# A change to a kernel

A Trainium2 kernel in Tile. Each change is traced through the code before it is run; then its result is given, and at the end why.

## The inputs

From the reference program:

~~~python
D_MODEL = 1024
BATCH = 1
SEQ = 512
DEPTH = 1
PLE_DIM = 256
RMS_EPS = 1e-6
ROPE_THETA = 10000.0
RET_HEADS = 8
RET_DK = D_MODEL // RET_HEADS
RET_DV = 2 * RET_DK
RET_CHUNK = 128
RET_QK_W = RET_HEADS * RET_DK
RET_V_W = RET_HEADS * RET_DV
NSA_HEADS = 16
NSA_GROUPS = 2
NSA_HPG = NSA_HEADS // NSA_GROUPS
NSA_DH = 64
NSA_Q_W = NSA_HEADS * NSA_DH
NSA_KV_W = NSA_GROUPS * NSA_DH
NSA_GATE_W = 3 * NSA_HEADS
CMP_LEN = 32
CMP_STRIDE = 16
CMP_HIDDEN = 256
SEL_BLOCK = 64
SEL_TOPN = 8
WINDOW = 512
NSA_QBLOCK = 64
FORCE_SCORE = 1e6
NEG_INF = -1e30
MLP_HIDDEN = 4 * D_MODEL
IN_SPLITS = [RET_QK_W, RET_QK_W, RET_V_W, RET_V_W, NSA_Q_W] + [NSA_KV_W] * 6 + [NSA_GATE_W]
D_IN = sum(IN_SPLITS)
kernel_name = "hybrid_retention_nsa_gated_block"
_drawn_inputs = setup_inputs
def setup_inputs(seed: int = 0) -> dict:
    key = jax.random.key(seed)
    ks = jax.random.split(key, 24)
    nrm = lambda k, shape, fan_in: jax.random.normal(k, shape, jnp.float32) * (fan_in ** -0.5)
    gain = lambda k, shape: 1.0 + 0.02 * jax.random.normal(k, shape, jnp.float32)
    L = DEPTH
    offs = jax.random.randint(ks[2], (BATCH, 1), 0, 1024, dtype=jnp.int32)
    return {
        "x": jax.random.normal(ks[0], (BATCH, SEQ, D_MODEL), jnp.float32),
        "p": jax.random.normal(ks[1], (DEPTH, BATCH, SEQ, PLE_DIM), jnp.float32),
        "positions": offs + jnp.arange(SEQ, dtype=jnp.int32)[None, :],
        "norm_mix_g": gain(ks[3], (L, D_MODEL)),
        "w_in": nrm(ks[4], (L, D_MODEL, D_IN), D_MODEL),
        "ret_gn_g": gain(ks[5], (L, RET_V_W)),
        "w_ret_o": nrm(ks[6], (L, RET_V_W, D_MODEL), RET_V_W),
        "cmp_pe_k": 0.1 * jax.random.normal(ks[7], (L, CMP_LEN, NSA_DH), jnp.float32),
        "cmp_k_w1": nrm(ks[8], (L, CMP_LEN * NSA_DH, CMP_HIDDEN), CMP_LEN * NSA_DH),
        "cmp_k_w2": nrm(ks[9], (L, CMP_HIDDEN, NSA_DH), CMP_HIDDEN),
        "cmp_pe_v": 0.1 * jax.random.normal(ks[10], (L, CMP_LEN, NSA_DH), jnp.float32),
        "cmp_v_w1": nrm(ks[11], (L, CMP_LEN * NSA_DH, CMP_HIDDEN), CMP_LEN * NSA_DH),
        "cmp_v_w2": nrm(ks[12], (L, CMP_HIDDEN, NSA_DH), CMP_HIDDEN),
        "w_nsa_o": nrm(ks[13], (L, NSA_Q_W, D_MODEL), NSA_Q_W),
        "w_merge_gate": nrm(ks[14], (L, D_MODEL, 2 * D_MODEL), D_MODEL),
        "w_out": nrm(ks[15], (L, D_MODEL, D_MODEL), D_MODEL),
        "norm_mlp_g": gain(ks[16], (L, D_MODEL)),
        "w_mlp_up": nrm(ks[17], (L, D_MODEL, MLP_HIDDEN), D_MODEL),
        "w_mlp_down": nrm(ks[18], (L, MLP_HIDDEN, D_MODEL), MLP_HIDDEN),
        "norm_ple_g": gain(ks[19], (L, D_MODEL)),
        "w_ple_gate": nrm(ks[20], (L, D_MODEL, D_MODEL), D_MODEL),
        "w_ple_proj": nrm(ks[21], (L, PLE_DIM, D_MODEL), PLE_DIM),
        "norm_final_g": gain(ks[22], (D_MODEL,)),
    }
def setup_inputs(seed=0):
    import zlib
    import numpy as np
    out = dict(_drawn_inputs(seed))
    spreads = {}
    factors = {'norm_mix_g': 4.362,
     'ret_gn_g': 8.0,
     'cmp_pe_k': 22.559,
     'cmp_pe_v': 30.16,
     'norm_mlp_g': 12.611,
     'norm_ple_g': 200.0,
     'norm_final_g': 22.487,
     'w_ple_gate': 21.688,
     'p': 8.0,
     'w_ple_proj': 8.0}
    for name, (base, spread) in spreads.items():
        noise = np.random.default_rng([zlib.crc32(name.encode()), seed]).standard_normal(out[name].shape)
        drawn = base * np.exp(spread * noise) if base else spread * noise
        out[name] = __import__('jax').numpy.asarray(drawn.astype(out[name].dtype))
    for name, factor in factors.items():
        out[name] = (out[name] * factor).astype(out[name].dtype)
    return out
~~~

## The kernel

This version passes the check below. Parts that the changes do not touch are left out, as marked.

~~~python
from contextlib import ExitStack
import numpy as np
import concourse.bass as bass
import concourse.tile as tile
from concourse import mybir
F32 = mybir.dt.float32
F32R = mybir.dt.float32r
I32 = mybir.dt.int32
AF = mybir.ActivationFunctionType
ALU = mybir.AluOpType
AX = mybir.AxisListType
PSUM = bass.MemoryType.PSUM
P = 128
S = 512
D = 1024
KT = D // P
NH = 8
NQ = 4
# ... lines 19 to 29 left out
C_COLS = 294
G_MIX, G_MLP, G_PLE, G_GN = 0, 8, 16, 24
class Piece:
    def __init__(self, src, n=1024, width=512, keep=None, mark=0):
# ... lines 34 to 39 stand in the diff
                w = self.n // len(self.src)
                sp.dma_start(self.raw[:, i * w : (i + 1) * w], x)
        else:
            sp.dma_start(self.raw, self.src)
    def parts(self, c0=0, c1=None):
        return [(self, i) for i in range(c0 // self.width, -(-(c1 or self.n) // self.width))] if self.width else [(self, 0)]
    def cols(self, c0, c1):
        i = c0 // self.width
        c = slice(c0 - i * self.width, c1 - i * self.width)
        return self.hi[i][:, c], self.lo[i][:, c]
class Item:
    def __init__(self, cost, pe=None, post=None, parts=(), look=None, apart=False, eager=False):
        self.cost, self.pe, self.post, self.parts = cost, pe, post, tuple(parts)
        self.apart = apart
        self.eager = eager
        self.look = (4 - len(self.parts) if self.parts else 0) if look is None else look
# ... lines 56 to 67 left out
class Op:
    def __init__(self, eng, cost, fn, deps=(), prio=0.0, take=(), give=()):
        self.eng, self.cost, self.fn, self.deps, self.prio = eng, cost, fn, [d for d in deps if d], prio
        self.take, self.give = tuple(take), tuple(give)
        self.end = None
def arrange(ops, rings):
# ... lines 74 to 76 left out
    slot, out = {}, []
    ops = list(ops)
    while ops:
# ... lines 80 to 98 left out
        t, _, i = best
# ... lines 100 to 111 left out
def _layer_kernel(ctx, tc, a, out):
    nc = tc.nc
    pe, act, dve, pool, sp = nc.tensor, nc.scalar, nc.vector, nc.gpsimd, nc.sync
    ctx.enter_context(tc.manual_schedule())
    open_pools = {}
    P_ = {}
    def open_(name, **kw):
        g = tc.tile_pool(name=name, reuse_waits="tile", **kw)
        P_[name] = g.__enter__()
# ... lines 121 to 126 left out
    wp = open_("wp", bufs=2)
    sm = open_("sm", bufs=2)
    dram = open_("dram", bufs=1, space=bass.MemoryType.DRAM)
    psp = open_("psp", bufs=1, space=PSUM)
    def bank(tag, shape=(P, S)):
        return psp.tile(list(shape), F32, tag=tag, name="ps_" + tag, bufs={"s": 2, "t": 2}.get(tag, 1))
    psp.tile([P, 2 * S], F32, tag="s", name="ps_s", bufs=2)
    order, pieces_ = [], []
    deferred = []
    done, issued = set(), [0]
    def issue(p):
        if p.keep:
            if p.raw is None:
                p.raw = P_[p.keep].tile([P, p.n], F32, name=f"raw_{p.keep}_{p.mark}")
                p.load(sp)
        elif p.raw is None:
            assert pieces_[issued[0]] is p
            issued[0] += 1
            p.raw = wp.tile([P, p.n], F32, tag="raw", name="raw", bufs=3)
            p.load(sp)
    def split(n, low=True, eng=dve):
        split_part(*order[n], low, eng)
# ... lines 149 to 154 stand in the diff
            return
        issue(p)
        if not p.width:
            return
        c = slice(i * p.width, min((i + 1) * p.width, p.n))
        if i not in p.hi:
            p.hi[i] = part_tile(p, i, c, "hi")
            act.activation(p.hi[i], p.raw[:, c], AF.Copy)
        if low and i not in p.lo:
            p.lo[i] = part_tile(p, i, c, "lo")
            eng.tensor_tensor(p.lo[i], p.raw[:, c], p.hi[i].bitcast(F32), op=ALU.subtract)
# ... lines 166 to 171 left out
    def defer(fn):
        deferred.append(fn)
    def run(items):
        for it in items:
            order.extend(it.parts)
        for p, _ in order:
            if p not in pieces_ and not p.keep:
                pieces_.append(p)
        n = 0
# ... lines 181 to 187 stand in the diff
            for p, _ in it.parts:
                if not p.width and not p.keep:
                    used(p)
            if it.post and it.eager:
                it.post()
# ... lines 193 to 199 stand in the diff
                    fn()
            if it.post and not it.eager:
                it.post()
    def mm3(ps, sh, sl, mh, ml, first, last, again=False):
        pe.matmul(ps, sh, mh, start=first, stop=False, skip_group_check=again)
        pe.matmul(ps, sh, ml, start=False, stop=False, skip_group_check=again)
        pe.matmul(ps, sl, mh, start=False, stop=last, skip_group_check=again)
    def dense(tag, pieces, xs, post, nsub=2, off=0):
        st = {}
        get, nk = xs
        mats = [(pieces[(k + off) // 8], (k + off) % 8 * P, k) for k in range(nk)]
        its, seen = [], set()
        for part in np.array_split(np.arange(nk), nsub):
# ... lines 213 to 219 left out
            def go(mine=mine):
# ... lines 221 to 228 left out
    def rsqrt(v, n, tag, eng=dve):
# ... lines 230 to 240 left out
        eng.tensor_tensor(q, y, y, op=ALU.mult)
        eng.tensor_tensor(q, q, v, op=ALU.mult)
        eng.tensor_scalar(r, q, 0.375, -1.25, op0=ALU.mult, op1=ALU.add)
        eng.tensor_tensor(r, r, q, op=ALU.mult)
        then(y, r, 1.875, ALU.add, y)
        eng.tensor_tensor(q, y, y, op=ALU.mult)
# ... lines 247 to 249 left out
    def parts(pool_, t, tag, name, late=False, **kw):
        hi = pool_.tile(list(t.shape), F32R, tag=tag + "h", name=name + "h", **kw)
        lo = pool_.tile(list(t.shape), F32R, tag=tag + "l", name=name + "l", **kw)
        act.activation(hi, t, AF.Copy)
        low = lambda: dve.tensor_tensor(lo, t, hi.bitcast(F32), op=ALU.subtract)
        if late:
            defer(low)
        else:
            low()
        return hi, lo
    T = {"blk": {}}
# ... lines 261 to 263 left out
    ident_r = const.tile([P, P], F32R, name="ident_r")
    mask_r = const.tile([P, 256], F32R, name="mask_r")
    ones = const.tile([P, 2], F32, name="ones")
# ... lines 267 to 280 stand in the diff
            for t in range(NQ):
                for i, acc in enumerate(accs):
                    pe.matmul(ps[:, 2 * t : 2 * t + 2], T[acc][:, t * P : (t + 1) * P], ones[:, 0:2], start=i == 0, stop=i == len(accs) - 1)
            T["ss"] = ps
        def after():
            v = sm.tile([P, NQ], F32, tag=tag + "v", name="v")
            dve.tensor_scalar(v, T["ss"][:, 0 : 2 * NQ].rearrange("p (t o) -> p t o", o=2)[:, :, 0], 1.0 / D, EPS, op0=ALU.mult, op1=ALU.add)
            T[tag] = rsqrt(v, NQ, tag)
        return Item(0.3, sums, after)
    def over_partitions(tag, dst, where="t"):
        def go():
# ... lines 292 to 295 left out
    items = []
    add = items.append
    def tables():
        H = S // 2
# ... lines 300 to 319 left out
        def ends(n, name, cs, o):
            ang, kk, _ = T["tb"]
# ... lines 322 to 372 left out
        T["acc"] = ap.tile([P, S], F32, name="acc")
# ... lines 374 to 379 left out
        sq = T["acc"] if k == 0 else P_["a0"].tile([P, S], F32, tag="sq", name="sq", bufs=2)
        act.activation(sq, T["xT"][:, k, :], AF.Square)
        if k:
            dve.tensor_tensor(T["acc"], T["acc"], sq, op=ALU.add)
# ... lines 384 to 392 left out
            def post(nh=nh, t=t):
                if (nh, t) == (1, 2):
                    make_h(0)
                if nh == 0 and t < 2:
                    for k in ((4, 5), (7,))[t]:
                        square_x(k)
                sb = P_["a0"].tile([P, S], F32, tag="pps", name="pp_sb", bufs=8)
                if nh == 0 and t % 2:
                    dve.tensor_scalar_mul(sb, T["pp"], 0.5)
                else:
                    act.activation(sb, T["pp"], AF.Copy, scale=0.5)
                sp.dma_start(pp_dram[:, t, nh * S : (nh + 1) * S], sb)
# ... lines 405 to 413 left out
            t = T["ht", k] = P_["a0"].tile([P, S], F32, tag="ht", name="ht", bufs=3)
# ... lines 415 to 423 left out
    def rope_nsa(ps, scale=1.0, add=True):
        t1 = P_["nx"].tile([P, S], F32, tag="nr1", name="nr1")
        t2 = P_["nx"].tile([P, S], F32, tag="nr2", name="nr2")
# ... lines 427 to 431 left out
        pool.tensor_tensor(t1, t1, t2, op=ALU.add)
# ... lines 433 to 443 left out
        add(Item(0, None, lambda k=k: make_h(k + 2) if k + 2 <= KT else None))
        def go(k=k):
# ... lines 446 to 453 left out
        n1 = open_("n1", bufs=1)
# ... lines 455 to 469 left out
        p.raw = T["o_ret"][:, 2 * c : 2 * c + 2, :].rearrange("p a b -> p (a b)")
# ... lines 471 to 489 left out
        t1 = rope_nsa(ps)
# ... lines 491 to 497 left out
        def post(ps):
            t1 = rope_nsa(ps, 0.125)
            defer(lambda: take(t1))
# ... lines 501 to 519 left out
        its = []
# ... lines 521 to 529 left out
            def post(c2=c2):
                if i == 1:
                    load_cmp(0, 2 * c2)
                    load_cmp(0, 2 * c2 + 1)
                if c2 == 0:
                    return
                n1 = P_["n1"]
                pc = st["pcs"] = n1.tile([64, 256], F32, tag="pcs", name="pcs")
                act.activation(pc[0:62], st["pc"][64:126, 0:256], AF.Copy)
                dve.tensor_tensor(pc[0:62], pc[0:62], st["pc"][0:62, 0:256], op=ALU.add)
                pc = pc[0:62]
                sq = st["sq"] = n1.tile([64, 256], F32, tag="gl1", name="gl1")
                act.activation(sq[0:62], pc, AF.Square)
                dve.tensor_scalar(sq[0:62], sq[0:62], 0.044715, 1.0, op0=ALU.mult, op1=ALU.add)
                dve.tensor_tensor(sq[0:62], sq[0:62], pc, op=ALU.mult)
# ... lines 545 to 556 left out
            st["ht"] = P_["n1"].tile([P, 2, 64], F32, tag="ht", name="ht")
            dve.tensor_copy(st["ht"][:, :, 0:62], st["pt"][:, :, 0:62])
# ... lines 559 to 594 left out
        def post(ps):
            rw = P_["rw"]
            t1 = rw.tile([P, S], F32, tag="t1", name="rope1")
            t2 = rw.tile([P, S], F32, tag="t2", name="rope2")
            cos, sin = T["cos_r"], T["sin_r"]
            dve.tensor_tensor(t1, ps, cos, op=ALU.mult)
            dve.tensor_tensor(t2[0:64], ps[64:128], sin[64:128], op=ALU.mult)
            dve.tensor_tensor(t2[64:128], ps[0:64], sin[0:64], op=ALU.mult)
            dve.tensor_tensor(t1, t1, t2, op=ALU.add)
            R[h][which] = parts(rw, t1, "r" + which, "r" + which, late=True)
        return post
    def head_dense(h):
        its = []
# ... lines 608 to 628 left out
        for k2 in range(4):
            def go(k2=k2):
# ... lines 631 to 644 left out
    def head_core(h):
        r = R[h]
        r["in"] = []
        its = []
        def inner(m2):
            def go():
# ... lines 651 to 656 left out
            def post():
                for i in range(2):
                    mb = 2 * m2 + i
                    n = S - mb * P
                    t = P_["rw"].tile([P, S], F32, tag="t4", name="inn", bufs=2)
                    dve.tensor_tensor(t[:, :n], r["pi"][i][:, :n], r["dec"][:, :n], op=ALU.mult)
                    r["in"].append(parts(P_["rw"], t[:, :n], f"in{mb}", "in", late=True))
            return Item(0.8, go, post)
        its += [inner(0), inner(1)]
        def go():
            po = r["po"] = bank("s", (P, NQ, 256))
            vh, vl = r["v"]
            for nb in range(NQ):
                for mb in range(nb + 1):
                    ih, il = r["in"][mb]
                    c = slice((nb - mb) * P, (nb - mb + 1) * P)
                    mm3(po[:, nb, :], ih[:, c], il[:, c], vh[:, mb, :], vl[:, mb, :], mb == 0, mb == nb)
        def post():
            po = r["po"]
            mv = sm.tile([P, NQ, 2], F32, tag="mv", name="mv")
            bs = sm.tile([P, NQ, 6], F32, tag="bs", name="bs")
            for nb in range(NQ):
                dve.bn_stats(bs[:, nb, :], po[:, nb, :])
            for nb in range(NQ):
# ... lines 681 to 687 stand in the diff
                    dve.tensor_scalar(on[:, nb, :], po[:, nb, :], mv[:, nb, 0:1], rs[:, nb : nb + 1], op0=ALU.subtract, op1=ALU.mult)
            defer(normed)
        its.append(Item(3.3, go, post))
# ... lines 691 to 706 left out
        its.append(Item(0.9, turn, gated, eager=h == NH - 1))
        return its
    def ret_out(pr):
        its = []
        for n2 in range(KT // 2):
            p = Piece(a["w_ret_o"][pr, n2])
            for i in range(2):
                n = 2 * n2 + i
                def post(ps, n=n):
                    o = T["o_ret"][:, n, :]
                    if pr == 0:
                        act.activation(o, ps, AF.Copy)
                    else:
                        dve.tensor_tensor(o, ps, o, op=ALU.add)
                its += dense("dv"[i], [p], (lambda: R[2 * pr]["ret"] + R[2 * pr + 1]["ret"], 4), post, 1, off=4 * i)
        return its
    def mixed(dense_items, core_items, at=(2, 4, 5, 8)):
        o, core, n = [], dict(zip(at, core_items)), 0
        for it in dense_items:
            o.append(it)
            if it.cost > 2:
                n += 1
                if n in core:
                    o.append(core.pop(n))
        return o + list(core.values())
    d0 = head_dense(0)
    sil0, g0, v0, qk0 = d0[0], d0[1:5], d0[5:9], d0[9:13]
    c1, c0 = compress(1), compress(0)
    tb = table_items
    block_items = lambda i: [Item(0, None, lambda g=g: blocks(i, (g,))) for g in range(2)]
    b1, b0 = block_items(1), block_items(0)
# ... lines 738 to 744 stand in the diff
            o.append(it)
            while n < len(steps) * (i + 1) // len(its):
                o.append(Item(0, None, steps[n]))
# ... lines 748 to 754 stand in the diff
        if h % 2 == 0:
            items += ret_out(h // 2 - 1)
    q_cat = [None] * 4
    def q_rope(quad, pr, ps):
        st = {}
        def turn():
            st["t"], st["t2"] = rope_nsa(ps(), add=False)
        def both():
            pool.tensor_tensor(st["t"], st["t"], st["t2"], op=ALU.add)
# ... lines 764 to 776 left out
    def q_items(i, tag):
        def post(ps):
            turn, both, hi, lo = q_rope(i // 2, i % 2, lambda: ps)
            turn()
            both()
            defer(lambda: (hi(), lo()))
# ... lines 783 to 796 left out
    class Unit:
        def __init__(self, quad, qt):
            self.quad, self.qt, self.g = quad, qt, quad // 2
            self.qs = slice(qt * P, (qt + 1) * P)
            self.nk = (qt + 1) * P
            self.blocks = [(kb, br) for kb in range(qt + 1) for br in range(2)]
            if qt == 3:
                self.spans, self.base = [(0, 512, 32), (512, 1024, 544)], 0
            else:
                self.spans, self.base = [(224, 512, 0)] + ([(512, 512 + 256 * qt, 288)] if qt else []), 256
            self.t, self.pt = {}, {}
# ... lines 808 to 947 left out
    def fill_ops(p, prio, post):
# ... lines 949 to 953 left out
        raw = op("dma", 3.5, None, take=["raw"])
# ... lines 955 to 959 left out
        for k, it in enumerate(dense("d", [p], hs, lambda ps: st.update(ps=ps), 8)):
            i = k // 4
            last = op("pe", 0.65, it, [los[i], last], take=["d"] * (k == 0), give=[("hi", his[i]), ("lo", los[i])] * (k % 4 == 3))
            if k == 0:
                first = last
        post(op, lambda: st["ps"], last, first)
        return out
    def gate_ret(n, prio):
        o = lambda: T["o_ret"][:, n, :]
        def post(op, ps, last, first):
            th = op("act", 0.48, lambda: act.activation(ps(), ps(), AF.Tanh, scale=0.5), [last])
            op("dve", 0.66, lambda: dve.scalar_tensor_tensor(o(), ps(), 1.0, o(), op0=ALU.add, op1=ALU.mult), [th], give=[("d", first)])
        return fill_ops(Piece(a["w_merge_gate"][n]), prio, post)
    th = {}
    def gate_nsa(n, prio):
# ... lines 975 to 977 left out
        def post(op, ps, last, first):
            op("act", 0.48, lambda: tanh(ps), [last], give=[("d", first)])
# ... lines 980 to 982 left out
    def q_fill(i, prio):
        quad, pr = i // 2, i % 2
        def post(op, ps, last, first):
            rope, both, hi, lo = q_rope(quad, pr, ps)
            r = op("dve", 2.0, rope, [last], take=["nr"], give=[("d", first)])
            x = op("pool", 1.25, both, [r])
            h = op("act", 1.04, hi, [x], take=["q"] * (pr == 0))
            if pr == 0:
                q_taken[quad] = h
            q_done[quad].append(op("pool", 2.46, lo, [h], give=[("nr", r)]))
# ... lines 993 to 996 left out
    fill += [q_fill(4 + n, at) for n, at in enumerate((-1.5, 4.5, 4.5, 8.5))]
    for quad in (0, 1):
        q_taken[quad] = Op("dma", 0.0, None, take=["q"])
    ops = [q_taken[0], q_taken[1]] + sum(fill, [])
    scored, turned = {}, None
    for i, u in enumerate(units):
        mine, s_, turned = u.ops(i, q_done[u.quad], turned)
        ops += mine
        scored.setdefault(u.quad, []).extend(s_)
    for quad, s_ in scored.items():
        ops.append(Op("dma", 0.0, None, s_, give=[("q", q_taken[quad])]))
# ... lines 1008 to 1014 stand in the diff
        elif op.fn:
# ... lines 1016 to 1021 stand in the diff
        T["nsa_p"] = []
        open_("mp", bufs=1)
        open_("np", bufs=1)
# ... lines 1025 to 1034 left out
    def gate_items(n):
        def post(ps):
            th[n] = P_["mw"].tile([P, S], F32, tag="th", name="th", bufs=3 + 2)
            act.activation(th[n], ps, AF.Tanh, scale=0.5)
# ... lines 1039 to 1050 left out
    for q, it in enumerate(gate_items(3) + gate_items(3 + 1)):
# ... lines 1052 to 1056 left out
    def out_start():
        close("mw", "np", "th", "nf", "nx", "h")
        xp = open_("xp", bufs=1, side="right")
        T["x1"] = [xp.tile([P, S], F32, name=f"x1_{n}") for n in range(KT)]
        T["rb2"] = xp.tile([P, S], F32, name="rb2")
        T["gt"] = {}
        for k in range(KT // 2):
            for i in range(4):
                T["gt"][i, k] = [xp.tile([P, S], F32R, tag=f"gt{x}{i}{k}", name="gt") for x in "hl"]
        T["gf32"] = {}
        open_("gp", bufs=1)
# ... lines 1068 to 1080 stand in the diff
        else:
            defer(lambda: dve.scalar_tensor_tensor(lo, v, sign, hi.bitcast(F32), op0=ALU.mult, op1=ALU.subtract))
    def combined(n, g):
        x = T["x1"][n]
        H = S // 2
        k = n % 4
        if n < 4:
            t = T["gf32"][k] = P_["gp"].tile([P, S], F32, name=f"gf{k}")
            act.activation(t, x, AF.Copy, scale=gains[:, g + n : g + n + 1])
            taken("x00", k, t[:, :H])
# ... lines 1091 to 1096 left out
        t = P_["ew"].tile([P, S], F32, tag="t1", name="gf")
        act.activation(t, x, AF.Copy, scale=gains[:, g + n : g + n + 1])
        t0, d = T["gf32"][k], T["gd", k]
        taken("x10", k, t[:, :H])
        taken("x11", k, t[:, H:])
        pool.tensor_tensor(d, d, t[:, H:], op=ALU.add)
        pool.tensor_tensor(t0[:, H:], t[:, H:], t0[:, H:], op=ALU.subtract)
        pool.tensor_tensor(t0[:, :H], d, t[:, :H], op=ALU.subtract)
        def rest():
            taken("t2", k, d, -1.0)
# ... lines 1107 to 1126 stand in the diff
        def load_x(n=n):
            T["xs", n] = P_["ew"].tile([P, S], F32, tag="xs", name="xs")
            sp.dma_start(T["xs", n], a["xT"][:, n, :])
        def post_x(ps, n=n):
            dve.tensor_tensor(T["x1"][n], ps, T["xs", n], op=ALU.add)
# ... lines 1132 to 1143 stand in the diff
            def go():
                if first:
                    tag = {"a": "dv"[self.q % 2], "b": "t", "c": "s"}[ps_]
# ... lines 1147 to 1154 stand in the diff
        def after_m1(self):
            self.s = P_["ew"].tile([P, S], F32, tag="xs", name="s12")
            act.activation(self.s[:, :H], self.a, AF.Copy)
        def after_m2(self):
            self.r0 = P_["ew"].tile([P, S], F32, tag="t1", name="r0")
            dve.tensor_tensor(self.r0[:, :H], self.c, self.s[:, :H], op=ALU.add)
        def after_p6(self):
# ... lines 1162 to 1206 stand in the diff
        return it
    def mlp_start():
        close("gp", "mp", "oret")
        fp = open_("fp", bufs=1)
# ... lines 1211 to 1224 stand in the diff
    def pp(t, c0, c1):
# ... lines 1226 to 1237 stand in the diff
        for p in w_pg[1]:
            issue(p)
    add(Item(0, ple_start))
    def turn_x(t, f2):
        f = slice(f2 * S, (f2 + 1) * S)
        def go():
            T["xt"] = bank("t")
            for k in range(4):
                pe.transpose(T["xt"][:, k * P : (k + 1) * P], T["x1"][4 * f2 + k][:, t * P : (t + 1) * P], ident)
        return Item(0.44, go, lambda: dve.tensor_tensor(x2(t, f.start, f.stop), T["xt"], pp(t, f.start, f.stop), op=ALU.add))
# ... lines 1248 to 1251 left out
    def finish(t, c0, c1, ps, col, gained_=True):
# ... lines 1253 to 1262 left out
        def square():
            sq = P_["ew"].tile([P, S], F32, tag="sq", name="sq")
            act.activation(sq[:, : c1 - c0], x(), AF.Square, accum_out=T["ss2"][:, t, col : col + 1])
            if gained_:
                pool.tensor_tensor(x(), x(), T["gf"][:, f], op=ALU.mult)
        return gate_, take, square
    def deliver(t, cols):
        st = {}
        def factors():
            ss = T["ss2"][:, t, :]
            v = sm.tile([P, 1], F32, tag="fv", name="fv")
            dve.tensor_scalar(v, ss[:, 0:1], 1.0 / D, EPS, op0=ALU.mult, op1=ALU.add)
            for c in range(1, cols):
                dve.scalar_tensor_tensor(v, ss[:, c : c + 1], 1.0 / D, v, op0=ALU.mult, op1=ALU.add)
# ... lines 1277 to 1293 stand in the diff
        kk = k % 2
        w = w_pg[nh][k // 2].cols(kk * S + c0, kk * S + c1)
        mm3(ps[:, : c1 - c0], T["gx"][k][0][:, t * P : (t + 1) * P], T["gx"][k][1][:, t * P : (t + 1) * P], *w, k == 0, k == KT - 1)
    first = []
    for k in range(KT):
        for t in range(NQ):
            def go(k=k, t=t):
                if k == t == 0:
                    for i, x in enumerate(("d", "v", "s", "s")):
# ... lines 1303 to 1318 left out
    for t in range(NQ):
        for c0, c1 in ([(0, S)] if t < NQ - 1 else [(0, S // 2), (S // 2, S)]):
            for k2 in range(4):
                def go(t=t, c0=c0, c1=c1, k2=k2):
# ... lines 1323 to 1342 left out
def _tiles(w):
    k, n = w.shape
    return w.reshape(k // D, KT, P, n // P, P).transpose(0, 3, 2, 1, 4).reshape(k // D, n // P, P, KT * P)
# ... lines 1346 to 1354 left out
    for qt in range(NQ):
# ... lines 1356 to 1371 left out
def layout(x, p, positions, norm_mix_g, w_in, ret_gn_g, w_ret_o, cmp_pe_k, cmp_k_w1, cmp_k_w2, cmp_pe_v, cmp_v_w1, cmp_v_w2,
# ... lines 1373 to 1375 left out
    col = np.cumsum([0, 1024, 1024, 2048, 2048, 1024] + [128] * 6 + [48])
# ... lines 1377 to 1380 left out
    def cols(v):
        return v.reshape(-1, P).T
# ... lines 1383 to 1391 left out
    return {
# ... lines 1393 to 1402 left out
        "w_ret_o": w_ret_o[0].reshape(4, 4, P, 4, 2, P).transpose(0, 3, 2, 4, 1, 5).reshape(4, 4, P, 1024),
        "w_nsa": _tiles(np.concatenate([rot(kc), vc, rot(ksl), rot(kw), rot(nq)], 1))[0],
        "w_nvg": np.concatenate([vsl, vw, ng], 1).reshape(KT, P, 304).transpose(1, 0, 2),
        "cmp_pe": np.stack([pe_(cmp_pe_k[0], perm), pe_(cmp_pe_v[0], ident)], 1),
        "cmp_w1": np.stack([w1(cmp_k_w1[0], perm), w1(cmp_v_w1[0], ident)]),
        "cmp_w2": np.stack([w2(cmp_k_w2[0][:, perm]), w2(cmp_v_w2[0])], 1),
        "w_nsa_o": _tiles(w_nsa_o[0])[0],
# ... lines 1410 to 1416 stand in the diff
def kernel(**inputs):
    import concourse.bacc as bacc
    from concourse.bass_utils import run_bass_kernel_spmd
    nc = bacc.Bacc("TRN2", target_bir_lowering=False, num_devices=1)
    arrays, aps = {}, {}
    for name, v in layout(**{k: np.asarray(v) for k, v in inputs.items()}).items():
        v = np.ascontiguousarray(v)
        arrays[f"in_{name}_dram"] = v
        aps[name] = nc.dram_tensor(f"in_{name}_dram", v.shape, mybir.dt.from_np(v.dtype), kind="ExternalInput").ap()
    out = nc.dram_tensor("out_0_dram", (S, D), F32, kind="ExternalOutput").ap()
# ... lines 1427 to 1430 left out
~~~

## The check

Each version is built for the chip and then run in the instruction-level simulator with its race detector on. The run must end, and the outputs must be finite and agree with the reference within bounds. A version can fail by a data race, a semaphore race, a deadlock, NaN or inf, wrong values, a read of memory that it has not written, or a refusal by the build. The simulator fills memory that was never written with NaN and refuses most reads of bytes that still belong to an earlier tile. Tile gives a tile its slot at its first write; tiles of one tag take their slots in the order in which the code first writes them, while other ready work may be reordered; a deadlock over slots is found when the kernel is built.

## Change 1, to the kernel above

~~~diff
--- before.py
+++ after.py
@@ -34,6 +34,8 @@
         self.src, self.n, self.width = src, n, width
         self.keep, self.mark = keep, mark
         self.raw, self.hi, self.lo = None, {}, {}
+        self.other = ()
+        self.first = None
     def load(self, sp):
         if isinstance(self.src, list):
             for i, x in enumerate(self.src):
@@ -149,6 +151,8 @@
     def part_tile(p, i, c, tag):
         if p.keep:
             return P_[p.keep].tile([P, c.stop - c.start], F32R, name=f"{tag}_{p.keep}_{p.mark}_{i}")
+        if p.first is not None and (p.first + i) % 6 > 3:
+            return P_["ew"].tile([P, c.stop - c.start], F32R, tag=tag, name=tag, bufs=2)
         return wp.tile([P, c.stop - c.start], F32R, tag=tag, name=tag, bufs=4)
     def split_part(p, i, low=True, eng=dve):
         if not p.width and p.keep:
@@ -181,7 +185,7 @@
         for it in items:
             for _ in it.parts:
                 if not it.apart:
-                    split(n)
+                    split(n, eng=pool if order[n][1] in order[n][0].other else dve)
                 n += 1
             if it.pe:
                 it.pe()
@@ -193,7 +197,7 @@
             ahead, j = it.look, n
             while ahead and j < len(order) and (order[j][0].raw is not None or order[j][0].keep):
                 ahead -= bool(order[j][0].width)
-                split(j, ahead > 0)
+                split(j, ahead > 0, pool if order[j][1] in order[j][0].other else dve)
                 j += 1
             if it.pe and it.cost > 0.25:
                 for fn in [deferred.pop(0) for _ in range(len(deferred))]:
@@ -267,14 +271,20 @@
     half_pi = const.tile([P, 1], F32, name="half_pi")
     gate = const.tile([P, NQ, 48], F32, name="gate")
     pp_dram = dram.tile([P, NQ, D], F32, name="pp_dram")
-    w_up = a["w_mlp_up"].rearrange("(q i) k (j c) -> i j q k c", i=2, j=2)
-    sums = {x: dram.tile([16, P, S], F32, name=f"sum_{x}") for x in ("s1", "s2", "s3", "s4")}
-    def sum_steps(q):
-        d = {x: t[q].rearrange("q k c -> (q k) c") for x, t in sums.items()}
-        w = lambda i, j: w_up[i, j, q]
-        t = {x: t[q] for x, t in sums.items()}
-        todo = [("s1", w(1, 1), False), ("s3", w(0, 0), False), ("s1", w(1, 0), True), ("s3", w(1, 0), True), ("s2", w(0, 0), False), ("s2", t["s1"], True), ("s4", w(0, 1), False), ("s4", t["s2"], True)]
-        return [lambda x=x, src=src, add_=add_: pool.dma_start(t[x], src, **(dict(accum_op=ALU.add, max_dma_last_dim=4 * S) if add_ else {})) for x, src, add_ in todo]
+    wb, sums = {}, {}
+    for name in ("w_mlp_up", "w_mlp_down"):
+        wb[name] = a[name].rearrange("(q i) k (j c) -> i j q k c", i=2, j=2)
+        sums[name] = {x: dram.tile([16, P, S], F32, name=f"{x}_{name}") for x in ("s1", "s2", "s3", "s4")}
+    def sum_steps(chunks):
+        copies, adds = [], {}
+        for c, (name, q0) in enumerate(chunks):
+            q = slice(q0, q0 + 2)
+            w = lambda i, j: wb[name][i, j, q].rearrange("q k c -> k q c")
+            t = {x: v[q].rearrange("q k c -> k q c") for x, v in sums[name].items()}
+            copies.append([(t["s1"], w(1, 1)), (t["s3"], w(0, 0)), (t["s2"], w(0, 0)), (t["s4"], w(0, 1))])
+            for l, level in enumerate(([("s1", w(1, 0)), ("s3", w(1, 0))], [("s2", t["s1"])], [("s4", t["s2"])])):
+                adds.setdefault(c + l, []).extend((t[x], src) for x, src in level)
+        return [[lambda x=x: act.dma_start(*x) for x in g] for g in copies], [[lambda x=x: pool.dma_start(*x, accum_op=ALU.add, max_dma_last_dim=4 * S) for x in adds[n]] for n in sorted(adds)]
     def token_rstd(accs, tag, where="t"):
         def sums():
             ps = bank(where)
@@ -681,7 +691,7 @@
                 dve.bn_aggr(mv[:, nb, :], bs[:, nb, :])
             ve = sm.tile([P, NQ], F32, tag="ve", name="ve")
             dve.tensor_scalar_add(ve, mv[:, :, 1], EPS)
-            rs = rsqrt(ve, NQ, "gn", pool if h < NH - 1 else dve)
+            rs = rsqrt(ve, NQ, "gn")
             on = r["on"] = P_["rw"].tile([P, NQ, 256], F32, tag="on", name="on")
             def normed():
                 for nb in range(NQ):
@@ -738,7 +748,12 @@
     items += [vc[0], tb[0], vc[1], Item(0, lambda: close("a0")), Item(0, ret_start), tb[1], v0[0], tb[2], v0[1], tb[3], v0[2], tb[4], b1[0]]
     items += [v0[3], tb[5], b1[1], Item(0, None, round_consts), kc[0], tb[6], kc[1], tb[7], ks[0], c1[0], ks[1], kw[0], c1[1], kw[1], c1[2], b0[0]]
     items += [sil0, g0[0], b0[1], g0[1], c1[3], g0[2], c0[0], g0[3], c1[4], c0[1], qk0[0], c0[2], qk0[1], c0[3], qk0[2], qk0[3], c0[4]]
-    folds_ = sum((sum_steps(slice(i, i + 2)) for i in range(0, 16, 2)), [])
+    chunks = [(name, 4 * qt + i) for qt in range(NQ) for name in wb for i in (0, 2)]
+    copies, adds = sum_steps(chunks[:8])
+    folds_ = []
+    for g in range(max(len(copies), 1 + len(adds))):
+        folds_ += (copies[g] if g < len(copies) else []) + (adds[g - 1] if 0 < g <= len(adds) else [])
+    copies2, adds2 = sum_steps(chunks[8:])
     def among(its, steps):
         o, n = [], 0
         for i, it in enumerate(its):
@@ -748,7 +763,7 @@
                 n += 1
         return o
     for h in range(1, NH):
-        its = among(mixed(head_dense(h), head_core(h - 1)), folds_[64 * (h - 1) // 7 : 64 * h // 7])
+        its = among(mixed(head_dense(h), head_core(h - 1)), folds_[len(folds_) * (h - 1) // 6 : len(folds_) * h // 6])
         if h == 1:
             its.append(Item(0, lambda: close("n1")))
         items += its
@@ -1008,7 +1023,11 @@
     rings = {"s": 2, "t": 2, "v": 1, "d": 1, "pth": 2, "ptl": 2, "pch": 1, "ol": 1, "raw": 3, "hi": 4, "lo": 4, "nr": 1, "q": 2}
     rings.update({f"pr{qt}": 1 for qt in range(NQ)})
     ops = arrange(ops, rings)
+    copies2 = sum(copies2, [])
+    every = len(ops) // (len(copies2) + 2)
     for i, op in enumerate(ops):
+        if i % every == every - 1 and copies2:
+            add(Item(0, copies2.pop(0)))
         if isinstance(op.fn, Item):
             op.fn.apart, op.fn.look, op.fn.cost = True, 0, 0
             add(op.fn)
@@ -1016,6 +1035,9 @@
             add(Item(0, op.fn))
         if i == len(ops) - 12:
             add(Item(0, look=2))
+    assert not copies2
+    adds2 = sum(adds2, [])
+    merge_at = len(items)
     ms = []
     def merge_start():
         close("aw", "q", "kv")
@@ -1068,13 +1090,13 @@
         open_("ew", bufs=2, side="right")
     add(Item(0, out_start))
     SEVEN = ("x00", "x10", "x11", "t1", "t2", "t3", "t4")
-    def seventh(x, k):
+    def seventh(x, k, of="gt"):
         i = SEVEN.index(x)
-        hi, lo = T["gt"][i // 2, k]
+        hi, lo = T[of][i // 2, k]
         c = slice(i % 2 * (S // 2), i % 2 * (S // 2) + S // 2)
         return hi[:, c], lo[:, c]
-    def taken(x, k, v, sign=1.0):
-        hi, lo = seventh(x, k)
+    def taken(x, k, v, sign=1.0, of="gt"):
+        hi, lo = seventh(x, k, of)
         act.activation(hi, v, AF.Copy, scale=sign)
         if sign == 1.0:
             defer(lambda: dve.tensor_tensor(lo, v, hi.bitcast(F32), op=ALU.subtract))
@@ -1107,20 +1129,20 @@
             taken("t3", k, t0[:, H:])
             taken("t4", k, t0[:, :H])
         defer(rest)
-    def gained(n, g, acc, seven=False):
+    def gained(n, g, acc, mlp=False):
         x = T["x1"][n]
-        if seven:
+        if mlp:
             combined(n, g)
         else:
             hi, lo = T["gx"][n]
             gc = gains[:, g + n : g + n + 1]
             act.activation(hi, x, AF.Copy, scale=gc)
-            dve.scalar_tensor_tensor(lo, x, gc, hi.bitcast(F32), op0=ALU.mult, op1=ALU.subtract)
+            defer(lambda: dve.scalar_tensor_tensor(lo, x, gc, hi.bitcast(F32), op0=ALU.mult, op1=ALU.subtract))
         if n == 0:
-            T[acc] = P_["ew"].tile([P, S], F32, tag="acc", name="acc")
+            T[acc] = P_["ew"].tile([P, S], F32, tag="acc" if mlp else "acc2", name="acc", bufs=2 if mlp else 1)
             act.activation(T[acc], x, AF.Square)
         else:
-            sq = P_["ew"].tile([P, S], F32, tag="sq", name="sq")
+            sq = P_["ew"].tile([P, S], F32, tag="sq" if mlp else "sq2", name="sq", bufs=2)
             act.activation(sq, x, AF.Square)
             dve.tensor_tensor(T[acc], T[acc], sq, op=ALU.add)
     for n in range(KT):
@@ -1132,12 +1154,12 @@
             defer(lambda: gained(n, G_MLP, "acc1", True))
         add(Item(0, load_x))
         items += dense(next_bank(), [Piece(a["w_out"][n])], (lambda: ms, KT), post_x)
-    hid = {}
     H = S // 2
-    class UpPair:
-        def __init__(self, q):
+    class Pair:
+        def __init__(self, name, q):
             self.q = q
-            self.w = {"m1": w_up[0, 0, q], "m2": w_up[0, 1, q], "p4": w_up[1, 1, q], "p5": sums["s1"][q], "p6": sums["s2"][q], "p7": sums["s3"][q], "p3": sums["s4"][q]}
+            w, t = wb[name], sums[name]
+            self.w = {"m1": w[0, 0, q], "m2": w[0, 1, q], "p4": w[1, 1, q], "p5": t["s1"][q], "p6": t["s2"][q], "p7": t["s3"][q], "p3": t["s4"][q]}
         def product(self, name, piece, col):
             ps_, x, first = {"p5": ("b", "t1", True), "m1": ("a", "x00", True), "m2": ("c", "x10", True), "p6": ("a", "t2", False), "p3": ("b", "x11", False),
                              "p7": ("a", "t3", False), "p4": ("a", "t4", False)}[name]
@@ -1147,8 +1169,8 @@
                     setattr(self, ps_, bank(tag, (P, H)))
                 ps = getattr(self, ps_)
                 for k in range(4):
-                    mm3(ps, *piece.cols(col + k * P, col + k * P + P), *seventh(x, k), first and k == 0, k == 3, not first)
-            return Item(1.4, go, getattr(self, "after_" + name, None), piece.parts(col, col + S))
+                    mm3(ps, *piece.cols(col + k * P, col + k * P + P), *seventh(x, k, self.of), first and k == 0, k == 3, not first)
+            return Item(1.4, go, getattr(self, "after_" + name), piece.parts(col, col + S), 5)
         def after_p5(self):
             self.s5 = P_["ew"].tile([P, H], F32, tag="sq", name="s5")
             act.activation(self.s5, self.b, AF.Copy)
@@ -1162,45 +1184,74 @@
             act.activation(self.s[:, H:], self.a, AF.Copy)
         def after_p3(self):
             dve.tensor_tensor(self.r0[:, H:], self.b, self.s[:, H:], op=ALU.add)
-            self.squares(0, self.r0)
+            self.row0()
         def after_p7(self):
             self.r1 = P_["ew"].tile([P, S], F32, tag="acc", name="r1")
             dve.tensor_tensor(self.r1[:, H:], self.a, self.s5, op=ALU.add)
+            self.half1()
         def after_p4(self):
-            dve.tensor_copy(self.r1[:, :H], self.a)
-            self.squares(1, self.r1)
-        def squares(self, i, t):
-            n = 2 * (self.q % 8) + i
-            hi = P_["hid"].tile([P, S], F32R, tag=f"hh{n}", name="hh")
-            lo = P_["hid"].tile([P, S], F32R, tag=f"hl{n}", name="hl")
-            dve.scalar_tensor_tensor(t, t, 0.0, t, op0=ALU.min if i else ALU.max, op1=ALU.mult)
-            act.activation(hi, t, AF.Copy)
-            defer(lambda: dve.tensor_tensor(lo, t, hi.bitcast(F32), op=ALU.subtract))
-            hid[self.q // 8, n] = hi, lo
-    def ups(hf):
-        qs = [UpPair(8 * hf + i) for i in range(8)]
-        order_ = [("p5", 0), ("m1", 0), ("p5", 1), ("m1", 1), ("m2", 0)]
-        for i in range(6):
+            self.row1()
+    class Up(Pair):
+        of = "gt"
+        def row0(self):
+            k, r0 = self.q % 4, self.r0
+            d = self.d = P_["ew"].tile([P, H], F32, tag="hd", name="hd", bufs=2)
+            if k == 0:
+                hid_start()
+            dve.scalar_tensor_tensor(r0, r0, 0.0, r0, op0=ALU.max, op1=ALU.mult)
+            pool.tensor_tensor(d, r0[:, :H], r0[:, H:], op=ALU.subtract)
+            taken("x00", k, r0[:, :H], of="ht")
+            defer(lambda: taken("t1", k, d, of="ht"))
+        def half1(self):
+            n = self.r1[:, H:]
+            dve.scalar_tensor_tensor(n, n, 0.0, n, op0=ALU.min, op1=ALU.mult)
+            taken("x11", self.q % 4, n, of="ht")
+        def row1(self):
+            k, d, r0, r1 = self.q % 4, self.d, self.r0, self.r1
+            act.activation(r1[:, :H], self.a, AF.Copy)
+            dve.scalar_tensor_tensor(r1[:, :H], r1[:, :H], 0.0, r1[:, :H], op0=ALU.min, op1=ALU.mult)
+            taken("x10", k, r1[:, :H], of="ht")
+            d2 = P_["ew"].tile([P, H], F32, tag="hd", name="hd", bufs=2)
+            pool.tensor_tensor(d2, d, r1[:, H:], op=ALU.add)
+            pool.tensor_tensor(r0[:, H:], r1[:, H:], r0[:, H:], op=ALU.subtract)
+            pool.tensor_tensor(r0[:, :H], d2, r1[:, :H], op=ALU.subtract)
+            def rest():
+                taken("t2", k, d2, -1.0, "ht")
+                taken("t3", k, r0[:, H:], of="ht")
+                taken("t4", k, r0[:, :H], of="ht")
+            defer(lambda: defer(rest))
+    def hid_start():
+        T["ht"] = {(i, k): [P_["hid"].tile([P, S if i < 3 else H], F32R, tag=f"h{x}{i}{k}", name="ht") for x in "hl"] for k in range(4) for i in range(4)}
+    class Down(Pair):
+        of = "ht"
+        def added(self, n, r, op):
+            dve.tensor_tensor(r, r, T["rb2"], op=ALU.mult)
+            x = T["x1"][n]
+            dve.tensor_tensor(x, x, r, op=op)
+            if self.q // 4 == NQ - 1:
+                defer(lambda: gained(n, G_PLE, "acc2"))
+        def row0(self):
+            self.added(2 * (self.q % 4), self.r0, ALU.add)
+        def half1(self):
+            pass
+        def row1(self):
+            act.activation(self.r1[:, :H], self.a, AF.Copy)
+            self.added(2 * (self.q % 4) + 1, self.r1, ALU.subtract)
+    def seven(kind, name, qt):
+        qs = [kind(name, 4 * qt + i) for i in range(4)]
+        order_ = [("p5", 0), ("m1", 0), ("p5", 1), ("m1", 1), ("m2", 0)] if kind is Up else [("m1", 0), ("p5", 0), ("m1", 1), ("p5", 1), ("m2", 0)]
+        for i in range(2):
             order_ += [("p6", i)] + [("m1", i + 1)] * (i > 0) + [("p3", i), ("p7", i), ("p5", i + 2), ("m2", i + 1), ("p4", i)]
-        order_ += [("p6", 6), ("m1", 7), ("p3", 6), ("m2", 7), ("p7", 6), ("p6", 7), ("p4", 6), ("p7", 7), ("p3", 7), ("p4", 7)]
-        assert len(order_) == 56
+        order_ += [("p6", 2), ("m1", 3), ("p3", 2), ("m2", 3), ("p7", 2), ("p6", 3), ("p4", 2), ("p7", 3), ("p3", 3), ("p4", 3)]
+        assert len(set(order_)) == len(order_) == 28
+        pooled = {(x, i) for x in ("m2", "p3") for i in range(4)} | ({("p7", 3)} if kind is Up else {("m1", 0), ("m1", 1)})
         out_ = []
-        for i in range(0, 56, 2):
+        for i in range(0, 28, 2):
             pc = Piece([qs[q].w[x] for x, q in order_[i : i + 2]])
+            pc.first, T["part"] = T["part"], T["part"] + 2
+            pc.other = {c for c in range(2) if order_[i + c] in pooled}
             out_ += [qs[q].product(x, pc, c * S) for c, (x, q) in enumerate(order_[i : i + 2])]
         return out_
-    def down(hf, n):
-        def post(ps):
-            x = T["x1"][n]
-            t = P_["ew"].tile([P, S], F32, tag="t1", name="dn")
-            dve.tensor_tensor(t, ps, T["rb2"], op=ALU.mult)
-            dve.tensor_tensor(x, x, t, op=ALU.add)
-            if hf == 1:
-                if n == 0:
-                    T["gx"] = [tuple(P_["xp"].tile([P, S], F32R, tag=f"gt{x}{i % 4}{i // 4}", name="gx") for x in "hl") for i in range(KT)]
-                gained(n, G_PLE, "acc2")
-        ps_ = [Piece(a["w_mlp_down"][hf, n, c]) for c in range(2)]
-        return dense(("d", "v", "s", "s")[n % 4], ps_, (lambda: [hid[hf, i] for i in range(16)], 16), post, 4)
     def over_squared():
         it = over_partitions("n1", lambda: T["rb2"], "s")
         it.post = lambda: act.activation(T["rb2"], T["bc"], AF.Square)
@@ -1211,14 +1262,18 @@
         T["gf"] = fp.tile([P, D], F32, name="gf")
         T["ss2"] = fp.tile([P, NQ, 3], F32, name="ss2")
         open_("hid", bufs=1)
+    def gx_start():
+        T["gx"] = [tuple(P_["xp"].tile([P, S], F32R, tag=f"gt{x}{i % 4}{i // 4}", name="gx") for x in "hl") for i in range(KT)]
     def load_pp():
         xp = P_["xp"]
         free = [f"gt{x}{i}{k}" for k in (2, 3) for i in range(4) for x in "hl"]
         T["x2"] = [xp.tile([P, S], F32R, tag=free[i], name="x2t").bitcast(F32) for i in range(8)]
         T["pp8"] = [xp.tile([P, S], F32R, tag=free[8 + i], name="ppx").bitcast(F32) for i in range(8)]
-        for i in range(8):
+    def one_pp(i):
+        if i < 8:
             sp.dma_start(T["pp8"][i], pp_dram[:, i // 2, i % 2 * S : i % 2 * S + S])
-        sp.dma_start(T["gf"], a["norm_final_g"].broadcast_to([P, D]))
+        else:
+            sp.dma_start(T["gf"], a["norm_final_g"].broadcast_to([P, D]))
     def x2(t, c0, c1):
         i = c0 // S
         return T["x2"][2 * t + i][:, c0 - i * S : c1 - i * S]
@@ -1226,12 +1281,19 @@
         i = c0 // S
         return T["pp8"][2 * t + i][:, c0 - i * S : c1 - i * S]
     add(Item(0, mlp_start))
-    u0 = ups(0)
-    items += u0[:8] + [token_rstd(("acc1",), "n1", "s")] + u0[8:16] + [over_squared()] + u0[16:]
-    items += sum((down(0, n) for n in range(KT)), [])
-    items += ups(1)
-    dn = [down(1, n) for n in range(KT)]
-    items += dn[0] + [Item(0, load_pp)] + sum(dn[1:], [])
+    T["part"] = 0
+    u0 = seven(Up, "w_mlp_up", 0)
+    items += u0[:8] + [token_rstd(("acc1",), "n1", "s")] + u0[8:14] + [over_squared()] + u0[14:]
+    items += seven(Down, "w_mlp_down", 0)
+    items += seven(Up, "w_mlp_up", 1)
+    items[merge_at:] = among(items[merge_at:], adds2)
+    items += seven(Down, "w_mlp_down", 1)
+    for qt in (2, 3):
+        items += seven(Up, "w_mlp_up", qt)
+        dn = seven(Down, "w_mlp_down", qt)
+        items += [*dn[:4], Item(0, gx_start), Item(0, load_pp), *among(dn[4:], [lambda i=i: one_pp(i) for i in range(9)])] if qt == 3 else dn
+    for it in items[-6:]:
+        it.look = 3
     def ple_start():
         close("hid")
         open_("fw", bufs=1)
@@ -1277,17 +1339,21 @@
             st["r"] = rsqrt(v, 1, "fn")
         def scaled():
             r = st["r"]
-            o = P_["fw"].tile([P, D], F32, tag="o", name="o", bufs=4)
+            if t < 2:
+                o = P_["fw"].tile([P, D], F32, tag="o", name="o", bufs=2)
+                o0, o1 = (o[:, i * S : i * S + S] for i in range(2))
+            else:
+                o0, o1 = (P_["ew"].tile([P, S], F32, tag=("xs", "acc")[t - 2], name="o") for _ in range(2))
             rows = slice(t * P, (t + 1) * P)
-            act.activation(o[:, 0:S], x2(t, 0, S), AF.Copy, scale=r[:, 0:1])
-            (act if cols == 3 else sp).dma_start(out[rows, 0:S], o[:, 0:S])
+            act.activation(o0, x2(t, 0, S), AF.Copy, scale=r[:, 0:1])
+            (act if cols == 3 else sp).dma_start(out[rows, 0:S], o0)
             if cols == 3:
                 c = S + S // 2
-                dve.tensor_scalar_mul(o[:, S:c], x2(t, S, c), r[:, 0:1])
-                dve.scalar_tensor_tensor(o[:, c:], x2(t, c, D), r[:, 0:1], T["gf"][:, c:], op0=ALU.mult, op1=ALU.mult)
+                dve.tensor_scalar_mul(o1[:, : S // 2], x2(t, S, c), r[:, 0:1])
+                dve.scalar_tensor_tensor(o1[:, S // 2 :], x2(t, c, D), r[:, 0:1], T["gf"][:, c:], op0=ALU.mult, op1=ALU.mult)
             else:
-                dve.tensor_scalar_mul(o[:, S:], x2(t, S, D), r[:, 0:1])
-            sp.dma_start(out[rows, S:], o[:, S:])
+                dve.tensor_scalar_mul(o1, x2(t, S, D), r[:, 0:1])
+            sp.dma_start(out[rows, S:], o1)
         return factors, scaled
     w_pg = [[Piece(a["w_ple_gate"][nh, c], keep="fw" if nh else None, mark=c) for c in range(4)] for nh in range(2)]
     def ple(nh, t, k, ps, c0=0, c1=S):
@@ -1410,7 +1476,7 @@
         "w_merge_gate": _tiles(w_merge_gate[0])[0],
         "w_out": _tiles(w_out[0])[0],
         "w_mlp_up": _tiles(w_mlp_up[0])[0],
-        "w_mlp_down": _tiles(w_mlp_down[0]).reshape(2, 2, KT, P, 1024).transpose(0, 2, 1, 3, 4),
+        "w_mlp_down": _tiles(w_mlp_down[0]).reshape(NQ * KT, P, NQ, 2, P).transpose(0, 1, 3, 2, 4).reshape(NQ * KT, P, D),
         "w_ple_gate": _wide(w_ple_gate[0], S, 2),
         "norm_final_g": norm_final_g.reshape(1, D),
     }
~~~

### Trace

1. The hunks in order:
   - `Piece` gains `other` and `first`. `part_tile` sends parts 4 and 5 of every six to `ew` tags `hi`/`lo`, bufs 2.
   - `split` may put the low part on `pool`.
   - `sums` doubles to two weights; copies go on `act` DMA and adds on `pool` DMA.
   - `rsqrt` of the group norm moves to `dve`.
   - `folds_`, `copies2` and `adds2` are spread over items.
   - `seventh`/`taken` gain `of`; `gained` gets tags `acc2`/`sq2`.
   - `UpPair` becomes `Pair`/`Up`/`Down` with `T["ht"]` in `hid`.
   - `load_pp` is split, output tiles use `ew` tags `xs`/`acc`, and `w_mlp_down` is relaid.

2. Does the six-part ring evict a part still to be read? An item with `look` 5 reads part m and splits up to m+5, which replaces part m-1 of the same residue. Part m-1's matmuls are already emitted. In `wp` the sequence is 0,1,2,3,6,7: part 6 takes part 0's slot, and is split no earlier than item 1, after item 0 read it. At the end, 8*28 = 224 parts; 218 and 219 have residues 2 and 3, 222 and 223 have 0 and 1. The first `w_ple_gate` part therefore takes 218's slot, and is split first by item 219. `items[-6:]` holds four products and two `one_pp` items; their `look` of 3 reaches at most three parts ahead, and the third gate part takes 222's slot after item 223. The ring holds. The raw issue ahead is in left-out lines.

3. Are the DRAM sums complete before use? Chunks are (name, 4*qt+i): the first eight cover qt 0 and 1 of both weights. `adds` keys are c+l, so 0 to 9; `folds_` emits `copies[g]` then `adds[g-1]`, so a chunk's copy always precedes its add. Within a chunk, s1, then s2, then s4 lie in successive groups. Slices over `// 6` finish at h = 6; h = 7 takes nothing. The second half has 32 copies; `every = len(ops)//34` gives at least 34 places, so `assert not copies2` holds. `adds2` ends with `seven(Up, ..., 1)`, and the first reader is Up of qt 2, a whole Down later. The Trainium skill's DMA page says two DMAs are unordered without a wait on the completion semaphore; these are accesses to `dram.tile` tiles, whose dependencies Tile turns into waits. Accumulation stays on `pool`, as that page requires; plain copies on `act` are legal.

4. Is the algebra right? S1 = W11+W10, S3 = W00+W10, S2 = W00+S1, S4 = W01+S2. `row0` forms d = x00-x01; `row1` forms d2 = d+x11, t2 = -d2, t3 = x11-x01, t4 = d2-x10. Row 1, left half: m1+p6+p7+p4 has W00 coefficient x00-d2+t3 = 0, W10 coefficient -x00, W11 coefficient -x10: minus the row. Right half: p5 added gives -x01 and -x11. Row 0, right half: W00 gets x00-d2+x11 = x01. The Up rectifier uses min for the negated row and yields a positive square; `Down` subtracts the negated row.

5. Does the weight layout match? Up q writes `r0`, tile 2q, as k = q%4 of the first half and `r1`, tile 2q+1, of the second. The reshape `(32, P, 4, 2, P)` transposed to parity first puts even tiles in columns 0:512 and odd tiles in 512:1024. Output n = 2*(q%4)+i agrees with `"(q i)"`.

6. Are all `ht` parts written before the first Down read? `hid_start` runs in `row0` at k = 0, before any `taken`. The end of Up is p7 3, p3 3, p4 3. The post of p3 3 writes x00 hi; p4 3's deferred list writes its lo and t1 hi; its post writes x10 hi. Down m1 0 reads x00: complete. Its deferred list writes t1 lo and x10 lo and re-defers `rest`. p5 0 reads t1: complete. `rest` runs after p5 0 and its lows after m1 1; p6 0, the first reader of t2, comes after p5 1 and m2 0. x11 lo, deferred by p7 3, is written in p3 3. Every read has its writer in front.

7. Does `ht` shape fit? t4 has index 6, so i = 3 and columns 0:256; tile i = 3 is [P, 256].

8. Temporary rings, two slots each:
   - `hd`: d(3) takes d(2)'s slot, whose t1 low was emitted by then; d2(3) takes d2(2)'s slot in p4 3's post, after that item's deferred list emitted the t2 low.
   - `t1`: r0(3) at m2 3 takes r0(1)'s slot; r0(1)'s lows are emitted in p3 2, earlier.
   - `acc`: r1(0) takes the second slot at product index 7; r1(1), index 14, takes `acc1`'s slot after `token_rstd`, which sits behind index 7.
   - `xs`: s(2) at m1 2 comes after p3 0.
   - `sq`: p5 i+2 comes after p7 i.

9. Does overwriting `r0[:, :H]` hit the pending x00 low? That low is deferred from p3's post and emitted before p4's post, so it precedes the overwrite.

10. PSUM: `a` on `d`/`v` by q%2, single slot: m1 2 follows p4 0, m1 3 follows p4 1, and the next phase's m1 0 follows p4 2. `b` on `t`, two slots: p5 2 follows p3 0. `c` is read in m2's own post. Each accumulator owns its bank, so the first_mm clear, which the skill's PSUM page puts over the whole bank, hits no neighbour. `after_` exists for all seven names.

11. `gx` takes the `gt` tags with k 0 and 1, `load_pp` those with 2 and 3; both are made in the last Down, after every Up read. `gx_start` sits behind four items; the first `gained` comes after p3. gx[7] is deferred past the last product; the `first` loop reads k = 7 only after 28 earlier gate products.

12. Space: `hid` is 4*2*(3*2+1) = 56 KiB against 64 before; `ew` grows by acc2 2, sq2 4, hd 2, hi 4, lo 4 = 16 KiB to about 32; `o` shrinks by 8. With `xp` 82, `wp` 28 and `gf` 4 the MLP phase is near 202 KiB plus constants, against about 208. The tenants during the merge and the full constants are left out, so the exact total cannot be formed; this is the remaining doubt.

13. Engines: the new `pool` `tensor_tensor` operations touch SBUF only; PSUM is read by `act` and `dve`. Output tiles in `xs` and `acc` are fully written before their DMA.

14. Weighing: no ordering, value or unwritten-read fault was found. The riskiest new access is Down's read of `T["ht"]`, closed by the deferred chain and `order_`, whose p6 0 comes after p5 1 and m2 0. Space is the only open risk; the forecast is a pass.

Verdict before the run: it passes the check (chance of passing: 77 in 100).

### Result

The version passed the check.

## Why change 1 passed

A near version deadlocked:

~~~text
DeadlockException: Deadlock detected!
Tile raw_13416 (needed by I-13417, InstDMACopy from kernel.py::42) is waiting for a slot of tag 'raw' (without tag= or offset=, a tile's tag is its name) of pool 'wp' (bufs=3); all of that tag's slots are held by raw_13287, raw_13330, raw_13371.
Tile sq_13399 (needed by I-13400, InstActivation from kernel.py::1143) is waiting for a slot of tag 'sq' (without tag= or offset=, a tile's tag is its name) of pool 'ew' (bufs=2); all of that tag's slots are held by s5_13252, s5_13354.
If the tiles on a line above must be live at the same time, raise bufs= for their tag or give some of them another tag.
  line 1478, in kernel: with tile.TileContext(nc) as tc:
~~~

From that version to this one (the hunks that bear on the fault; 10 others are left out):

~~~diff
--- before.py
+++ after.py
@@ -1135,10 +1138,10 @@
             gc = gains[:, g + n : g + n + 1]
             act.activation(hi, x, AF.Copy, scale=gc)
-            dve.scalar_tensor_tensor(lo, x, gc, hi.bitcast(F32), op0=ALU.mult, op1=ALU.subtract)
+            defer(lambda: dve.scalar_tensor_tensor(lo, x, gc, hi.bitcast(F32), op0=ALU.mult, op1=ALU.subtract))
         if n == 0:
             T[acc] = P_["ew"].tile([P, S], F32, tag="acc" if mlp else "acc2", name="acc", bufs=2 if mlp else 1)
             act.activation(T[acc], x, AF.Square)
         else:
-            sq = P_["ew"].tile([P, S], F32, tag="sq", name="sq")
+            sq = P_["ew"].tile([P, S], F32, tag="sq" if mlp else "sq2", name="sq", bufs=2)
             act.activation(sq, x, AF.Square)
             dve.tensor_tensor(T[acc], T[acc], sq, op=ALU.add)
@@ -1226,5 +1230,5 @@
             dve.tensor_tensor(x, x, r, op=op)
             if self.q // 4 == NQ - 1:
-                gained(n, G_PLE, "acc2")
+                defer(lambda: gained(n, G_PLE, "acc2"))
         def row0(self):
             self.added(2 * (self.q % 4), self.r0, ALU.add)
~~~

The easiest place to break is the two-slot `ew` tag `sq`. `after_p5` puts `s5` there, and `after_p7` reads it later through `self.s5`. In the order `("p3", i), ("p7", i), ("p5", i + 2), ("m2", i + 1), ("p4", i)`, when `p4` of pair 0 posts, the `s5` of pairs 1 and 2 are both still unread, so `sq` is full.

In the last `Down`, `row1` then calls `gained(1, G_PLE, "acc2")`, which needs a square tile. The near version took it from `tag="sq"`. The message shows this: `sq_13399`, needed by an activation, waits while `s5_13252` and `s5_13354` hold both slots. Likely these are pairs 1 and 2. Freeing one needs the `p7` of pair 1, whose products and splits come later in the code; `raw_13416` also lacks a slot.

The passing version writes `tag="sq" if mlp else "sq2"`, so these squares no longer compete with `s5`. The added `defer` around `gained` is likely no cure alone: the deferred square runs in the `p6` item of pair 1, where both `s5` are still live (not run). The rule, that a tile waits for a free slot of its tag, comes from the message. The near version stopped in the build, so no program reached a chip.

The trace in hindsight. The forecast was right. Step 8 came closest: its "`sq`: p5 i+2 comes after p7 i" is true and keeps `s5` within two slots. It did not say that the squares of `gained` in the last `Down`, if put on that tag, would compete with `s5`; `sq2` appears only as a listed name in step 1 and a size in step 12. The reasons therefore close the `s5` ring but miss the deadlock the near version met. Recounted: 224 parts, 64 fold steps, 56 KiB of `hid`, about 202 KiB for the pools that step 12 names, constants not counted. The pass settles the space doubt of step 12 for the build. Step 2 left the early `raw` issue to left-out lines, and step 12 left the merge-phase tenants there.

To carry over. When a helper that allocates a temporary is called inside a pipelined order, count the tiles of its tag still unread at that call: if they fill the tag's `bufs` and their readers come later in the code, held behind the helper by a fixed engine order such as `tc.manual_schedule()` gives here, give the helper its own tag or the tag more `bufs`, or move the call behind those readers.
